# State-space and pooling mixer block with gating, output projection, layer norm

A Trainium2 kernel in Tile, and a series of changes to it. Each change is traced through the code, then its result is given.

The kernel transposes 2048 prompt rows and 8 sample rows into `xT` as high and low parts, and `proj` multiplies them by split weights in 24 matmuls per chunk. A state-space branch (`params`, `tables`, `ssm_task`) and a windowed-mean branch (`pool_in`, `pool_diff`, `pool_gate`) feed a gated stage, an output projection and a layer norm. Generators queued on `line` fix, while the kernel is built, how the branches interleave, and `manual_schedule` keeps TensorE, ScalarE, VectorE and Pool in that written order. Tile supplies the semaphores and gives each tag `bufs` slots, and Python `Lock` objects such as `l_aux` and `l_wst` keep two generators off the same single slot. The branches hand their results to the last stage through DRAM tiles such as `y_d`, `gs_d` and `mp_d`.

## The inputs

The reference program's inputs, by name, type and shape:

~~~text
x_prompt: float32 [1, 2048, 1024]
x_sample: float32 [8, 1, 1024]
state_ssm_re: float32 [1, 8, 32, 64]
state_ssm_im: float32 [1, 8, 32, 64]
state_pool: float32 [1, 8, 15, 512]
w_in: float32 [1, 1024, 2048]
ssm_lambda_re: float32 [1, 32, 64]
ssm_lambda_im: float32 [1, 32, 64]
ssm_log_dt: float32 [1, 32]
ssm_b_re: float32 [1, 32, 64, 16]
ssm_b_im: float32 [1, 32, 64, 16]
ssm_c_re: float32 [1, 32, 16, 64]
ssm_c_im: float32 [1, 32, 16, 64]
ssm_d: float32 [1, 512]
glu_w: float32 [1, 512, 512]
glu_b: float32 [1, 512]
pool_w: float32 [1, 4, 128, 128]
pool_scale: float32 [1, 512]
w_out: float32 [1, 1024, 1024]
ln_g: float32 [1, 1024]
ln_b: float32 [1, 1024]
~~~

## The kernel

This version passes the check below. Parts that the changes do not touch are left out, as marked.

~~~python
import math
from contextlib import ExitStack
import concourse.bass as bass
import concourse.tile as tile
from concourse import mybir
from concourse.masks import make_identity
from concourse._compat import with_exitstack
F32 = mybir.dt.float32
F32R = mybir.dt.float32r
I32 = mybir.dt.int32
AF = mybir.ActivationFunctionType
ALU = mybir.AluOpType
PSUM = bass.MemoryType.PSUM
DRAM = bass.MemoryType.DRAM
P = 128
D = 1024
SEQ = 2048
NB = 8
KT = 8
T = 8
NCK = SEQ // T
GP = 16
NST = 64
CH = 16
WINDOWS = (2, 4, 8, 16)
BUF = 15
ALPHA = 2.0 ** 0.25
EPS = 1e-5
MAGIC = 12582912.0
# ... lines 30 to 35 left out
NG = 4
HC = NCK // 4
CHUNKS_U = ((0, 256, 0), (256, 256, 0), (512, 512, 0), (1024, 512, 0), (1536, 256, 0), (1792, 256, NB))
CHUNKS = ((0, 512, 0), (512, 512, 0), (1024, 512, 0), (1536, 256, 0), (1792, 256, NB))
HL = ((0, 0), (0, 1), (1, 0))
class Line:
    def __init__(self):
        self.t = 0.0
        self.tasks = []
    def add(self, gen, delay=0.0):
        self.tasks.append([self.t + delay, gen])
        return gen
    def go(self, dt):
        self.t += dt
        self.run()
    def run(self):
        while True:
            ready = [x for x in self.tasks if x[0] <= self.t]
            if not ready:
                return
            x = min(ready, key=lambda y: y[0])
            self.step(x)
    def step(self, x):
        try:
            x[0] = max(x[0], self.t) + next(x[1])
        except StopIteration:
            self.tasks.remove(x)
    def finish(self, gen):
        while any(x[1] is gen for x in self.tasks):
            self.t = max(self.t, min(x[0] for x in self.tasks))
            self.run()
    def drain(self):
        while self.tasks:
            self.t = max(self.t, min(x[0] for x in self.tasks))
            self.run()
class Lock:
    def __init__(self):
        self.held = False
    def get(self):
        while self.held:
            yield 0.2
        self.held = True
    def free(self):
        self.held = False
# ... lines 80 to 87 left out
):
    nc = tc.nc
    E = mybir.EngineType
# ... lines 91 to 93 left out
    V, S, G = nc.vector, nc.scalar, nc.gpsimd
    line = Line()
    l_aux, l_wst, l_df, l_diff = Lock(), Lock(), Lock(), Lock()
    const = ctx.enter_context(tc.tile_pool(name="const", bufs=1))
    big = ctx.enter_context(tc.tile_pool(name="big", bufs=1))
    wpool = ctx.enter_context(tc.tile_pool(name="wpool", bufs=3))
    wst = ctx.enter_context(tc.tile_pool(name="wstage", bufs=1))
    dram = ctx.enter_context(tc.tile_pool(name="dram", bufs=1, space=DRAM))
    mm = ctx.enter_context(tc.tile_pool(name="mm", bufs=3, space=PSUM))
    ax = ctx.enter_context(tc.tile_pool(name="ax", bufs=1, space=PSUM))
    prs = ExitStack()
    pr = prs.enter_context(tc.tile_pool(name="pr", bufs=2, space=PSUM))
    def bank(name):
        return mm.tile([P, 512], F32, tag="bank", name=name)
    def aux(name):
        return ax.tile([P, 512], F32, tag="aux", name=name)
    def pair(name):
        return pr.tile([P, 2, 512], F32, tag="pair", name=name)
    u_d = dram.tile([T, 512, NCK], F32, name="u_d")
    y_d = dram.tile([T, 512, NCK], F32, name="y_d")
    gs_d = dram.tile([4, P, SEQ + NB], F32, name="gs_d")
    mp_d = dram.tile([4, P, SEQ + NB], F32, name="mp_d")
    wt_d = dram.tile([8, 2, CH, GP, 2, P], F32, name="wt_d")
    sw_d = dram.tile([GP, P, 2, 2, P], F32, name="sw_d")
    qw_d = dram.tile([2, NST, 2, GP, 2, P], F32, name="qw_d")
    tb_d = dram.tile([GP, P, 2, HC], F32, name="tb_d")
    def transpose(out, in_, n):
        nc.tensor.transpose(out, in_, ident[:n, :n])
    def tt(out, a, b, op, eng=None):
        (eng or V).tensor_tensor(out=out, in0=a, in1=b, op=op)
    def sub_hi(src, hi, lo, eng=None):
        tt(lo, src, hi.bitcast(F32), ALU.subtract, eng)
    def split(src, hi, lo, eng=None):
        S.copy(out=hi, in_=src)
        sub_hi(src, hi, lo, eng)
    def cmul(out, a, z, m1, m2, sh, eng=None):
        tt(m1, a, z[0].to_broadcast(sh), ALU.mult, eng)
        tt(m2, a, z[1].to_broadcast(sh), ALU.mult, eng)
        tt(out[:, 0], m1[:, 0], m2[:, 1], ALU.subtract, eng)
        tt(out[:, 1], m1[:, 1], m2[:, 0], ALU.add, eng)
    xT = [[big.tile([P, KT, 1024 + NB * h], F32R, tag=f"x{a}{h}", name=f"x{a}{h}") for h in range(2)] for a in "hl"]
    def xcols(a, k, t0, n):
        h = t0 // 1024
        return xT[a][h][:, k, t0 - 1024 * h:t0 - 1024 * h + n]
    wtiles, ready, shared = {}, {}, {}
    def load_w(src, key, pool=None, tag="wst"):
        st = (pool or wst).tile([P, KT * P], F32, tag=tag, name=f"wst_{key}")
        k = src.shape[0] // P
        dma(out=st.rearrange("p (k c) -> p k c", k=k), in_=src.rearrange("(k p) c -> p k c", p=P))
        return st
    def split_w(st, key, eng=None):
        w = wpool.tile([P, 2, KT * P], F32R, tag="w", name=f"w_{key}")
        split(st, w[:, 0], w[:, 1], eng)
        wtiles[key] = w
    def w_task(src, key, delay=4.0):
        yield from l_wst.get()
        st = load_w(src, key)
        yield delay
        split_w(st, key)
        l_wst.free()
    def w_in_task(m, delay=4.0):
        return w_task(wi[:, P * m:P * m + P], m, delay)
    def proj(m, c):
        t0, n, s = c
        n += s
        ps = bank(f"pj{m}_{t0}")
        w = wtiles[m].rearrange("p a (k c) -> p a k c", k=KT)
        for i, (k, a, b) in enumerate([(k, 0, b) for k in range(KT) for b in range(2)] + [(k, 1, 0) for k in range(KT)]):
            nc.tensor.matmul(out=ps[:, :n], lhsT=w[:, a, k], rhs=xcols(b, k, t0, n), start=(i == 0), stop=(i == 23))
            if i % 3 == 2:
                line.go(3 * n / 2400.0)
        return ps
    ident = const.tile([P, P], F32, name="ident")
    us = const.tile([P, 4, NB], F32, name="us")
    ysum = const.tile([CH, 32, NB], F32, name="ysum")
    yss = const.tile([P, 4, NB], F32, name="yss")
    hs0 = const.tile([P, 2, NB, GP], F32, name="hs0")
    hsh = const.tile([P, 2, NB, GP], F32, name="hsh")
    bus = const.tile([P, 2, NB, GP], F32, name="bus")
    fin = const.tile([P, 2, GP], F32, name="fin")
    a1 = const.tile([P, 2, GP], F32, name="a1")
    r8 = const.tile([P, GP], F32, name="r8")
    gbT = const.tile([P, 8], F32, name="gbT")
    z7 = const.tile([P, 3, GP], F32, name="z7")
    def params(tmp, prod):
        nat = prod.tile([GP, 3, P], F32, tag="s1", name="nat")
        dt0 = tmp.tile([GP, 2], F32, name="dt0")
        nd = tmp.tile([GP, 32], F32, name="nd")
        ng = prod.tile([8, P], F32, tag="kf", name="ng")
# ... lines 183 to 189 left out
        bbar = tmp.tile([P, 2, GP, CH], F32, name="bbar")
# ... lines 191 to 193 left out
        for i, c in enumerate((c_re, c_im)):
            cn = prod.tile([P, 4, 2, NST], F32, tag=f"p{i + 1}", name=f"cn{i}")
# ... lines 196 to 207 left out
        lam = tmp.tile([P, 3, GP], F32, name="lam")
        V.tensor_copy(lam.rearrange("p a g -> p (a g)"), ps[:, 0:48])
        dT = tmp.tile([32, GP], F32, name="dT")
# ... lines 211 to 214 left out
        cc = tmp.tile([P, 2, GP, CH], F32, name="cc")
# ... lines 216 to 225 left out
        srt = prod.tile([P, 4, P], F32, tag="hl", name="srt")
# ... lines 227 to 231 left out
        def expo(out, z, shape, nm):
            zc, kf, r, acc = (tmp.tile(shape, F32, name=f"e{nm}{i}") for i in range(4))
            V.tensor_scalar(out=zc, in0=z, scalar1=88.0, scalar2=-87.0, op0=ALU.min, op1=ALU.max)
            V.tensor_scalar(out=kf, in0=zc, scalar1=LOG2E, scalar2=MAGIC, op0=ALU.mult, op1=ALU.add)
            V.tensor_scalar(out=kf, in0=kf, scalar1=MAGIC, scalar2=None, op0=ALU.subtract)
            V.scalar_tensor_tensor(out=r, in0=kf, scalar=-LN2_HI, in1=zc, op0=ALU.mult, op1=ALU.add)
            V.scalar_tensor_tensor(out=r, in0=kf, scalar=-LN2_LO, in1=r, op0=ALU.mult, op1=ALU.add)
            yield 1.0
            V.tensor_scalar(out=acc, in0=r, scalar1=1.0 / 5040, scalar2=None, op0=ALU.mult)
            for c in (1.0 / 720, 1.0 / 120, 1.0 / 24, 1.0 / 6, 0.5, 1.0):
                V.scalar_tensor_tensor(out=acc, in0=acc, scalar=c, in1=r, op0=ALU.add, op1=ALU.mult)
            sc = tmp.tile(shape, I32, name=f"e{nm}s")
            V.tensor_scalar(out=sc, in0=kf, scalar1=127.0, scalar2=8388608.0, op0=ALU.add, op1=ALU.mult)
            V.scalar_tensor_tensor(out=out, in0=acc, scalar=1.0, in1=sc.bitcast(F32), op0=ALU.add, op1=ALU.mult)
            yield 2.0
        dt = tmp.tile([P, GP], F32, name="dt")
        yield from expo(dt, lam[:, 2], [P, GP], "d")
        z2 = tmp.tile([P, 2, GP], F32, name="z2")
        tt(z2[:, 0], lam[:, 0], dt, ALU.mult)
        V.tensor_scalar(out=z2[:, 1], in0=z2[:, 0], scalar1=float(T), scalar2=None, op0=ALU.mult)
        mags = tmp.tile([P, 2, GP], F32, name="mags")
        yield from expo(mags, z2, [P, 2, GP], "m")
        V.tensor_copy(r8, mags[:, 1])
        th = tmp.tile([P, GP], F32, name="th")
        tt(th, lam[:, 1], dt, ALU.mult)
        mul = tmp.tile([P, 8], F32, name="mul")
# ... lines 258 to 260 left out
        X, kk, hf, acc = (tmp.tile(sh, F32, name=f"tr{i}") for i in range(4))
        r2, sgn = kk, hf
        zs = tmp.tile([P, 2, 8, GP], F32, name="zs")
        tt(X, th.unsqueeze(1).to_broadcast(sh), mul.unsqueeze(2).to_broadcast(sh), ALU.mult)
        V.tensor_scalar(out=kk, in0=X, scalar1=1.0 / math.pi, scalar2=MAGIC, op0=ALU.mult, op1=ALU.add)
        V.tensor_scalar(out=kk, in0=kk, scalar1=MAGIC, scalar2=None, op0=ALU.subtract)
        for c in (PI_1, PI_2, PI_3):
            V.scalar_tensor_tensor(out=X, in0=kk, scalar=-c, in1=X, op0=ALU.mult, op1=ALU.add)
        V.tensor_scalar(out=hf, in0=kk, scalar1=0.5, scalar2=MAGIC, op0=ALU.mult, op1=ALU.add)
        V.tensor_scalar(out=hf, in0=hf, scalar1=MAGIC, scalar2=None, op0=ALU.subtract)
        V.scalar_tensor_tensor(out=hf, in0=hf, scalar=-2.0, in1=kk, op0=ALU.mult, op1=ALU.add)
        yield 2.5
        tt(hf, hf, hf, ALU.mult)
        V.tensor_scalar(out=sgn, in0=hf, scalar1=-2.0, scalar2=1.0, op0=ALU.mult, op1=ALU.add)
        tt(r2, X, X, ALU.mult)
        V.tensor_scalar(out=acc, in0=r2, scalar1=1.0 / math.factorial(13), scalar2=None, op0=ALU.mult)
        for i in (11, 9, 7, 5, 3):
            V.scalar_tensor_tensor(out=acc, in0=acc, scalar=(-1.0) ** (i // 2) / math.factorial(i), in1=r2, op0=ALU.add, op1=ALU.mult)
        V.scalar_tensor_tensor(out=acc, in0=acc, scalar=1.0, in1=X, op0=ALU.add, op1=ALU.mult)
        tt(zs[:, 1], acc, sgn, ALU.mult)
        yield 2.5
        V.tensor_scalar(out=acc, in0=r2, scalar1=-1.0 / math.factorial(14), scalar2=None, op0=ALU.mult)
        for i in (12, 10, 8, 6, 4, 2):
            V.scalar_tensor_tensor(out=acc, in0=acc, scalar=(-1.0) ** (i // 2) / math.factorial(i), in1=r2, op0=ALU.add, op1=ALU.mult)
        V.scalar_tensor_tensor(out=zs[:, 0], in0=acc, scalar=1.0, in1=sgn, op0=ALU.add, op1=ALU.mult)
        yield 2.5
        for i in range(2):
            tt(a1[:, i], mags[:, 0], zs[:, i, 0], ALU.mult)
        yield from l_aux.get()
        ps = aux("ps_h0")
        for i in range(2):
# ... lines 292 to 296 left out
        pw = tmp.tile([P, 2, GP, 9], F32, name="pw")
# ... lines 298 to 301 left out
        for n in (1, 2, 4):
            m1 = tmp.tile([P, 2, GP, 4], F32, tag="tr0", name="pm1")
            m2 = tmp.tile([P, 2, GP, 4], F32, tag="tr1", name="pm2")
# ... lines 305 to 308 left out
        prv = [tmp.tile([P, GP, 8], F32, tag=f"tr{2 + c}", name=f"prv{c}") for c in range(2)]
# ... lines 310 to 312 left out
        den, nr, q0, q1, t0, t1 = (tmp.tile([P, GP], F32, name=f"q{i}") for i in range(6))
# ... lines 314 to 327 left out
        m1 = prod.tile([P, 2, GP, CH], F32, tag="p1", name="bm1")
        m2 = prod.tile([P, 2, GP, CH], F32, tag="p2", name="bm2")
        cmul(bbar, bbar, [q.unsqueeze(1).unsqueeze(3) for q in (q0, q1)], m1, m2, [P, 2, GP, CH])
        yield 2.0
        mask = tmp.tile([32, CH], F32, name="mask")
        tt(mask, ident[:32, 0:16], ident[:32, 16:32], ALU.add)
        diag = tmp.tile([32, 2, CH], F32, name="diag")
        z = prod.tile([P, 512], F32R, tag="hl", name="wzero")
# ... lines 336 to 346 left out
        def q_products(g0):
            g2 = slice(g0, g0 + N2)
            bd = prod.tile([P, 2, N2, 2, CH], F32, tag="bd", name="bd", bufs=2)
# ... lines 350 to 352 left out
            T1 = prod.tile([P, 2, N2, 9, CH], F32, tag="p1", name="qp1")
            T2 = prod.tile([P, 2, N2, 9, CH], F32, tag="p2", name="qp2")
# ... lines 355 to 359 left out
            Q = prod.tile([P, 2, N2, 9, CH], F32, tag="p3", name="qq", bufs=2)
# ... lines 361 to 366 left out
        for g0 in range(0, GP, N2):
# ... lines 368 to 372 left out
            if g0 % NG == 0:
                kv = tmp.tile([32, NG, 2, P], F32R, tag="kv", name=f"kv{g0}")
            S1 = prod.tile([P, 2, N2, 8, CH], F32, tag="s1", name="sp1")
            S2 = prod.tile([P, 2, N2, 8, CH], F32, tag="s2", name="sp2")
# ... lines 377 to 399 left out
            kf = prod.tile([32, N2, 8, CH], F32, tag="kf", name="kf")
            S.copy(out=kf.rearrange("p g t c -> p (g t c)"), in_=ps[:32, 0, 0:N2 * P])
            sv = prod.tile([P, 4, 2, P], F32R, tag="hl", name="sv")
# ... lines 403 to 410 left out
            QH = tabs[0].tile([P, 2, N2, 2, P], F32R, tag="qh", name="qh")
# ... lines 412 to 420 left out
    def tables():
        while "table" not in ready or "x" not in ready:
            yield 0.5
        zs = shared["zs"]
        for q in range(4):
            tb = tabs[0].tile([P, 2, 4, HC], F32, tag="tb", name=f"tb{q}")
            V.memset(tb[:, 0, :, 0:1], 1.0)
            V.memset(tb[:, 1, :, 0:1], 0.0)
            for lv in range(6):
                n = 2 ** lv
                mt = tabs[0].tile([P, 2, 2, 128], F32, tag="mt", name="mt")
                mv = [mt[:, i, :, :4 * n].rearrange("p a (g c) -> p a g c", g=4) for i in range(2)]
                cmul(tb[:, :, :, n:2 * n], tb[:, :, :, 0:n],
                     [zs[:, c, 1 + lv, 4 * q:4 * q + 4].unsqueeze(1).unsqueeze(3) for c in range(2)],
                     mv[0], mv[1], [P, 2, 4, n])
                yield (0.8, 0.8, 0.8, 1.0, 1.4, 2.2)[lv]
            for a in range(2):
                dma(out=tb_d[4 * q:4 * q + 4, :, a].rearrange("g p c -> p g c"), in_=tb[:, a])
            yield 7.0
    YS = (0.8, 1.0, 2.0, 4.0, 1.5, 0.5, 0.8)
    PY = (4.0, 3.0, 2.5)
    tabs = []
    make_identity(nc, ident)
    man = ExitStack()
    man.enter_context(tc.manual_schedule(engines={E.PE, E.Activation, E.DVE, E.Pool}))
    gts = ExitStack()
    ga = gts.enter_context(tc.tile_pool(name="ga", bufs=2))
    right, rx = ExitStack(), ExitStack()
    with tc.using_default_side("right"):
        ptmp = right.enter_context(tc.tile_pool(name="ptmp", bufs=1))
        prod = right.enter_context(tc.tile_pool(name="prod", bufs=1))
        xst = rx.enter_context(tc.tile_pool(name="xst", bufs=2))
    xstage = {}
    def load_x(i):
        if i == 2:
            xstage["w"] = wpool.tile([P, 2, D], F32, tag="w", name="xw")
        if i % 4 > 1:
            st = xstage["w"][:, i % 2]
        else:
            st = xst.tile([P, D], F32, tag="x", name=f"xst{i}")
        if i < 16:
            dma(out=st, in_=xp[P * i:P * i + P, :])
        else:
            dma(out=st[:NB], in_=xs)
        xstage[i] = st
    def put_x(i):
        st, n = xstage.pop(i), P if i < 16 else NB
        ps = pair(f"pt{i}")
        pv = ps.rearrange("p a b -> p (a b)").rearrange("p (k t) -> p k t", k=KT)
        for k in range(KT):
            transpose(pv[:, k, :n], st[:n, P * k:P * k + P], n)
        line.t += 0.9
        h, c = (i // 8, P * (i % 8)) if i < 16 else (1, 1024)
        hi, lo = (xT[a][h][:, :, c:c + n] for a in range(2))
        split(pv[:, :, :n], hi, lo)
    def u_tile(m, c):
        t0, n, s = c
        ps = proj(m, c)
        k0, nk = t0 // T, n // T
        ue = ga.tile([P, T, 64], F32, tag="g", name=f"ue{m}_{t0}")
        uv = ue.rearrange("p j k -> p (j k)")[:, :n].rearrange("p (j k) -> p j k", j=T)
        S.copy(out=uv, in_=ps[:, :n].rearrange("p (k j) -> p j k", j=T))
        dma(out=u_d[:, P * m:P * m + P, k0:k0 + nk].rearrange("j c k -> c j k"), in_=uv)
        if s:
            S.copy(out=us[:, m], in_=ps[:, n:n + s])
    load_x(0)
    load_x(1)
    st0 = load_w(wi[:, 0:P], 0)
    par = line.add(params(ptmp, prod))
    line.step(line.tasks[-1])
    load_x(2)
    load_x(3)
    st1 = load_w(wi[:, P:2 * P], 1, prod, "hl")
    put_x(0)
    load_x(4)
    put_x(1)
    load_x(5)
    split_w(st0, 0, G)
    put_x(2)
    load_x(6)
    split_w(st1, 1, G)
    line.t = 0.0
    tab = line.add(tables(), 10.0)
    def x_task():
        for i in range(3, 17):
            put_x(i)
            if i + 4 < 17:
                load_x(i + 4)
            done.append(i)
            yield 2.3
        rx.close()
        with tc.using_default_side("right"):
            tabs.append(rx.enter_context(tc.tile_pool(name="tabs", bufs=1)))
        ready["x"] = True
    done = [2]
    xg = line.add(x_task(), 0.8)
    def need_x(i):
        while not done or done[-1] < i:
            for x in line.tasks:
                if x[1] is xg:
                    line.step(x)
                    break
# ... lines 523 to 531 left out
    for i, c in enumerate(CHUNKS):
        u_tile(2, c)
        if i == 0:
            line.finish(w3)
    line.add(w_in_task(4, 3.0))
    for i, c in enumerate(CHUNKS):
        u_tile(3, c)
    w5 = line.add(w_in_task(5))
    sc_ = {}
    def ssm_setup():
        with tc.using_default_side("right"):
            sc = right.enter_context(tc.tile_pool(name="sc", bufs=1))
        sc_["ut"] = ut = sc.tile([P, 2, 272], F32, name="ut")
        sc_["uz"] = uz = sc.tile([P, 4, 8, 2, NB], F32, name="uz")
        sc_["hf"] = hf = sc.tile([P, 2, 265], F32, name="hf")
        sc_["sc"] = sc
        G.memset(uz, 0.0)
        G.memset(hf[:, :, 8:9], 0.0)
        for q in range(8):
            for i, r in ((0, 0), (1, 112)):
                dma(out=uz[r:r + CH, :, q, i], in_=us[CH * q:CH * q + CH])
    def ssm_load(gp):
        sc, ut, uz = sc_["sc"], sc_["ut"], sc_["uz"]
        wt = sc.tile([P, 2, 2, P], F32R, tag="wt", name=f"wt{gp}")
        ws = sc.tile([P, 2, 2, P], F32R, tag="ws", name=f"ws{gp}")
        tb = sc.tile([P, 2, HC], F32, tag="tb", name=f"tbl{gp}", bufs=2)
        for c in range(2):
            g = 2 * gp + c
            dma(out=ut[:, c, 8:264], in_=u_d[:, CH * g:CH * g + CH, :])
        dma(out=ws.bitcast(F32), in_=sw_d[gp])
        dma(out=tb, in_=tb_d[gp])
        for c in range(2):
            dma(out=wt[:, c].bitcast(F32), in_=wt_d[:, c, :, gp].rearrange("j c h o -> j c (h o)"))
        for i, o in ((0, 0), (1, 264)):
            G.tensor_copy(out=ut[:, :, o:o + NB], in_=uz[:, gp // 4, 2 * (gp % 4):2 * (gp % 4) + 2, i])
        loaded[gp] = wt, ws, tb
    loaded = {}
    def ssm_s(gp):
        wt, ws, tb, uh = loaded[gp]
        ps = pair(f"s{gp}")
        for c in range(2):
            for i, (a, b) in enumerate(HL):
                nc.tensor.matmul(out=ps[:, c, 0:264], lhsT=ws[:, c, a], rhs=uh[:, b, c, 8:272], start=(i == 0), stop=(i == 2))
        line.t += 0.66
        return ps
    def ssm_uh(gp):
        ut = sc_["ut"]
        uh = sc_["sc"].tile([P, 2, 2, 272], F32R, tag="uh", name=f"uh{gp}")
        split(ut, uh[:, 0], uh[:, 1], G)
        loaded[gp] += (uh,)
    def ssm_out(gp, py, hh, wq):
        for c in range(2):
            for i, (a, b) in enumerate(HL):
                nc.tensor.matmul(out=py[:, c, 0:264], lhsT=wq[:, c, a], rhs=hh[:, b, c], start=False, stop=(i == 2))
        line.t += 0.66
        yt = sc_["sc"].tile([P, 2, 264], F32, tag="yt", name=f"yt{gp}")
        S.activation(out=yt, in_=py[:, :, 0:264], func=AF.Gelu_apprx_tanh)
        for c in range(2):
            g = 2 * gp + c
            dma(out=y_d[:, CH * g:CH * g + CH, :], in_=yt[:, c, 8:264])
        G.tensor_copy(out=ysum[:, 2 * gp:2 * gp + 2], in_=yt[0:CH, :, 0:8])
    def ssm_task():
        while any(x[1] in (par, tab) for x in line.tasks):
            yield 0.5
        rx.close()
        right.close()
        ssm_setup()
        sc, ut, hf = sc_["sc"], sc_["ut"], sc_["hf"]
        ssm_load(0)
        yield 14.0
        ssm_uh(0)
        yield 2.5
        ps = ssm_s(0)
        yield 1.5
        prev = None
        sh = [P, 2, NCK // HC, HC]
        p0, p1 = slice(0, 64), slice(64, 128)
        for gp in range(GP):
            wt, ws, tb, uh = loaded.pop(gp)
            SP = sc.tile([P, 2, 264], F32, tag="SP", name=f"SP{gp}")
            for c in range(2):
                for a in range(2):
                    S.copy(out=SP[64 * c:64 * c + 64, a], in_=ps[64 * a:64 * a + 64, c, 0:264])
            cosb, sinb = (tb[:, i].unsqueeze(1).unsqueeze(1).to_broadcast(sh) for i in range(2))
            B = sc.tile([P, 2, NCK], F32, tag="B", name=f"B{gp}")
            A = SP[:, :, 0:NCK]
# ... lines 618 to 625 left out
            for h in range(NCK // HC):
                ini = [0.0, 0.0]
                if h:
                    e = B4[:, :, h - 1, HC - 1:HC]
                    it = sc.tile([P, 2, 1], F32, tag="ini", name=f"ini{gp}_{h}", bufs=2)
# ... lines 631 to 637 left out
            if prev:
                yield YS[1]
                ssm_out(*prev)
            yield YS[2]
            py = pair(f"y{gp}")
            for c in range(2):
# ... lines 644 to 648 left out
            wq = sc.tile([P, 2, 2, P], F32R, tag="wq", name=f"wq{gp}")
            for c in range(2):
                for a in range(2):
                    dma(out=wq[64 * a:64 * a + 64, c].bitcast(F32), in_=qw_d[c, :, a, gp])
            yield YS[3]
            tt(A4, B4, cosb, ALU.mult)
            tt(B4, B4, sinb, ALU.mult)
            o = [hf[64 * a:64 * a + 64, c, 9:265] for c in range(2) for a in range(2)]
            tt(o[0], A[p0, 0], B[p0, 1], ALU.subtract, G)
            tt(o[1], A[p0, 1], B[p0, 0], ALU.add)
            tt(o[2], A[p1, 0], B[p1, 1], ALU.subtract)
            tt(o[3], A[p1, 1], B[p1, 0], ALU.add)
            S.copy(out=hf[:, :, 0:8], in_=hsh[:, :, :, gp])
            if gp + 1 < GP:
                ssm_uh(gp + 1)
            yield YS[4]
            hh = sc.tile([P, 2, 2, 264], F32R, tag="hh", name=f"hh{gp}")
            split(hf[:, :, 0:264], hh[:, 0], hh[:, 1])
            S.copy(out=fin[:, :, gp:gp + 1], in_=hf[:, :, 264:265])
            prev = gp, py, hh, wq
            if gp + 1 < GP:
                yield YS[5]
                ps = ssm_s(gp + 1)
                yield YS[6]
        yield 3.0
        ssm_out(*prev)
    def ssm_end():
        for q in range(8):
            dma(out=yss[CH * q:CH * q + CH], in_=ysum.rearrange("c (m q) b -> c m q b", q=8)[:, :, q])
        yield 1.0
        m1 = ga.tile([P, 2, NB, GP], F32, tag="g", name="hm1")
        m2 = gt.tile([P, 2, NB, GP], F32, tag="ws", name="hm2")
        hsn = gt.tile([P, 2, NB, GP], F32, tag="pc", name="hsn")
        cmul(hsn, hs0, [a1[:, c].unsqueeze(1).unsqueeze(1) for c in range(2)], m1, m2, [P, 2, NB, GP], G)
        tt(hsn, hsn, bus, ALU.add, G)
        yield 8.0
        yield from l_aux.get()
        ps = aux("ps_fin")
        for a in range(2):
            transpose(ps[:, P * a:P * a + P], hsn[:, a].rearrange("p b g -> p (b g)"), P)
            transpose(ps[:16, 256 + P * a:256 + P * a + P], fin[:, a], P)
        yield 1.0
        hout = gt.tile([P, 2, P], F32, tag="ws", name="hout")
        fout = gt.tile([GP, 2, P], F32, tag="pc", name="fout")
        S.copy(out=hout.rearrange("p a c -> p (a c)"), in_=ps[:, 0:256])
        S.copy(out=fout.rearrange("p a c -> p (a c)"), in_=ps[:16, 256:512])
        l_aux.free()
        for a, o, f in ((0, o_re_s, o_re_p), (1, o_im_s, o_im_p)):
            dma(out=o[0].rearrange("b (a c) n -> (b a) (c n)", c=2), in_=hout[:, a])
            dma(out=f[0, 0].rearrange("(a c) n -> a c n", c=2),
                in_=fout[:, :, NST * a:NST * a + NST])
    def jm(ap):
        return ap.rearrange("p (k j) -> p j k", j=T)
    def silu2(ps, n, s, name):
        g = ga.tile([P, 512], F32, tag="g", name=f"g{name}")
        S.activation(out=g[:, :n].rearrange("p (j k) -> p j k", j=T), in_=jm(ps[:, :n]), func=AF.Tanh, scale=0.5)
        V.scalar_tensor_tensor(out=g[:, :n], in0=g[:, :n], scalar=1.0, in1=jm(ps[:, :n]), op0=ALU.add, op1=ALU.mult)
        if s:
            o = g[:, n:n + s]
            S.activation(out=o, in_=ps[:, n:n + s], func=AF.Tanh, scale=0.5)
            V.scalar_tensor_tensor(out=o, in0=o, scalar=1.0, in1=ps[:, n:n + s], op0=ALU.add, op1=ALU.mult)
        return g
    def gate(m, c):
        t0, n, s = c
        g = silu2(proj(4 + m, c), n, s, f"{m}_{t0}")
        dma(out=gs_d[m, :, t0:t0 + n + s], in_=g[:, :n + s])
    def pool_setup():
# ... lines 716 to 718 left out
        sp = gt.tile([120, 512], F32, tag="pc", name="sp")
# ... lines 720 to 731 left out
    def pool_in(gi, c):
        t0, n, s = c
        ps = proj(8 + gi, c)
        pc = gt.tile([P, 16 + 512], F32, tag="pc", name=f"pc{gi}_{t0}")
        if t0 == 0:
            G.memset(pc[:, 0:16], 0.0)
        else:
            pt, pn = pcs[gi]
            G.tensor_copy(out=pc[:, 0:16], in_=pt[:, pn:pn + 16])
        S.copy(out=pc[:, 16:16 + n + s], in_=ps[:, :n + s])
        pcs[gi] = (pc, n)
        return line.add(pool_diff(gi, c, pc), 0.1)
    dfs, gps = {}, {}
    def pool_diff(gi, c, pc):
        t0, n, s = c
        w = WINDOWS[gi]
        yield from l_diff.get()
        cur, d = pc, 1
        while d < w:
            nx = gt.tile([P, 16 + 512], F32, tag="ws", name=f"ws{gi}_{t0}_{d}")
            lo = 2 * d - 1
            tt(nx[:, lo:16 + n], cur[:, lo:16 + n], cur[:, lo - d:16 + n - d], ALU.add, G)
            cur, d = nx, 2 * d
        yield 2.5 + 2.0 * (len(bin(w)) - 3)
        yield from l_df.get()
        df = gt.tile([P, 512], F32, tag="df", name=f"df{gi}_{t0}", bufs=1)
        V.scalar_tensor_tensor(out=df[:, :n], in0=cur[:, 16:16 + n], scalar=1.0 / w, in1=pc[:, 16:16 + n],
                               op0=ALU.mult, op1=ALU.subtract)
        if t0 == 0:
            tt(df[:, 0:w - 1], cur[:, 16:15 + w], rcnt[:, 0:w - 1], ALU.mult)
            tt(df[:, 0:w - 1], df[:, 0:w - 1], pc[:, 16:15 + w], ALU.subtract)
        if s:
            ss = gt.tile([P, NB], F32, tag="ss", name=f"ss{gi}")
            tt(ss, sps[:, gi], pc[:, 16 + n:16 + n + s], ALU.add)
            V.scalar_tensor_tensor(out=df[:, n:n + s], in0=ss, scalar=1.0 / w, in1=pc[:, 16 + n:16 + n + s],
                                   op0=ALU.mult, op1=ALU.subtract)
            yield from l_aux.get()
            pq = aux(f"pq{gi}")
            transpose(pq[0:23, 0:P], pc[:, 1 + n:24 + n], P)
            pe = gt.tile([23, P], F32, tag="pe", name=f"pe{gi}", bufs=1)
            S.copy(out=pe, in_=pq[0:23, 0:P])
            l_aux.free()
            dma(out=o_pool_p[0, 0, :, P * gi:P * gi + P], in_=pe[0:15])
            dma(out=o_pool_s[0, :, 14, P * gi:P * gi + P], in_=pe[15:23])
        l_diff.free()
        dfs[gi, t0] = df
    def pool_gate(gi, c, df):
        t0, n, s = c
        g = silu2(proj(12 + gi, c), n, s, f"p{gi}_{t0}")
        while (gi, t0) not in dfs:
            yield 0.2
        df = dfs.pop((gi, t0))
        yield from l_aux.get()
        pm = aux(f"pm{gi}_{t0}")
        nc.tensor.matmul(out=pm[:, :n + s], lhsT=pw_sb[:, gi], rhs=df[:, :n + s], start=True, stop=True)
        l_df.free()
        line.t += 0.86 * n / 512
        yield 1.0
        sl = gbT[:, 4 + gi:5 + gi]
        V.scalar_tensor_tensor(out=g[:, :n], in0=jm(pm[:, :n]), scalar=sl, in1=g[:, :n], op0=ALU.mult, op1=ALU.mult)
        if s:
            V.scalar_tensor_tensor(out=g[:, n:n + s], in0=pm[:, n:n + s], scalar=sl, in1=g[:, n:n + s],
                                   op0=ALU.mult, op1=ALU.mult)
        l_aux.free()
        dma(out=mp_d[gi, :, t0:t0 + n + s], in_=g[:, :n + s])
    def step_now(gen):
        try:
            line.add(gen, next(gen))
        except StopIteration:
            pass
    sg = line.add(ssm_task(), 0.5)
    gt = pw_sb = rcnt = sps = None
    for m in range(4):
        if m == 3:
            gt = gts.enter_context(tc.tile_pool(name="gt", bufs=2))
            pw_sb = gt.tile([P, 4, P], F32, name="pw_sb", bufs=1)
            rcnt = gt.tile([P, 16], F32, name="rcnt", bufs=1)
            sps = gt.tile([P, 4, NB], F32, name="sps", bufs=1)
            line.add(pool_setup(), 0.0)
        nxt = (6, 7, 8, 12)[m]
        for i, c in enumerate(CHUNKS):
            gate(m, c)
            if i == 0:
                if m == 0:
                    line.finish(w5)
                wn = line.add(w_in_task(nxt))
        line.finish(wn)
    def pool_pair(gi, hook):
        todo = []
        for i, c in enumerate(CHUNKS):
            d = pool_in(gi, c)
            todo.append((c, d))
            hook(i, 0)
            if i >= 1:
                step_now(pool_gate(gi, *todo.pop(0)))
                hook(i - 1, 1)
        step_now(pool_gate(gi, *todo.pop(0)))
        hook(4, 1)
    for gi in range(3):
        ws_ = []
        def hook(i, part):
            if (i, part) == (0, 0):
                ws_.append(line.add(w_in_task(9 + gi)))
            if (i, part) == (4, 0):
                ws_.append(line.add(w_in_task(13 + gi)))
        pool_pair(gi, hook)
        for w_ in ws_:
            line.finish(w_)
    line.finish(sg)
    line.finish(line.add(ssm_end()))
    right.close()
    with tc.using_default_side("right"):
        yp = right.enter_context(tc.tile_pool(name="yp", bufs=1))
    KO = (4, 5, 6, 7, 0, 1, 2, 3)
    woT = {}
    pre = {}
    def wo_view(k):
        return woT[k // 4][:, k % 4]
    BO = (0, 3, 4, 1, 2)
    def prep(ck):
        t0, n0, s = CHUNKS[BO[ck]]
        n = n0 + s
        k0, nk = t0 // T, n0 // T
        yt = yp.tile([P, 4, 512], F32, tag="y", name=f"y{ck}")
        yh = yp.tile([P, 2, 4, 512], F32R, tag="yhl", name=f"yh{ck}")
        for m in range(4):
            dma(out=yt[:, m, :n0].rearrange("p (j k) -> p j k", j=T),
                in_=y_d[:, P * m:P * m + P, k0:k0 + nk].rearrange("j c k -> c j k"))
        yield 7.0
        for m in range(4):
            if s:
                G.tensor_copy(out=yt[:, m, n0:n], in_=yss[:, m])
            split(yt[:, m, :n], yh[:, 0, m, :n], yh[:, 1, m, :n])
            yield 0.7
        pre[ck] = yt, yh
    mixes = {}
    def prep_pool(ck):
        t0, n, s = CHUNKS[BO[ck]]
        n += s
        mix = mixes[ck]
        for m in range(0, 4, 2):
            yield from l_wst.get()
            mp = wst.tile([P, 2, 512], F32, tag="wst", name=f"mp{ck}_{m}")
            dma(out=mp[:, :, :n], in_=mp_d[m:m + 2, :, t0:t0 + n].rearrange("m p c -> p m c"))
            yield 5.0
            for i in range(2):
                split(mp[:, i, :n], mix[:, 0, 4 + m + i, :n], mix[:, 1, 4 + m + i, :n], G)
                yield 1.3
            l_wst.free()
    def new_mix(ck):
        mixes[ck] = big.tile([P, 2, KT, 512], F32R, tag=f"xl{1 - ck % 2}", name=f"mix{ck}")
    def wo_load(h):
        dma(out=stage[0][:, 0:4], in_=wo[512 * h:512 * h + 512, :].rearrange("(k p) c -> p k c", p=P))
    def wo_split(h):
        woT[h] = w = big.tile([P, KT // 2, 2, D], F32R, tag=f"xh{1 - h}", name=f"wo{h}")
        for k in range(4):
            split(stage[0][:, k], w[:, k, 0], w[:, k, 1], G if k % 2 else V)
            yield 1.5
    def wo_a():
        stage.append(big.tile([P, 6, D], F32, tag="xl0", name="stage"))
        wo_load(1)
        dma(out=stage[0][:, 4:6].rearrange("p a (m c) -> p a m c", m=2),
            in_=mp_d[:, :, 0:512].rearrange("(a m) p c -> p a m c", m=2))
        yield 9.0
        yield from wo_split(1)
        yield 1.5
        wo_load(0)
    def mix_a():
        for m in range(4):
            split(stage[0][:, 4 + m // 2, 512 * (m % 2):512 * (m % 2) + 512],
                  mixes[0][:, 0, 4 + m, :], mixes[0][:, 1, 4 + m, :], G if m % 2 else V)
            yield 1.0
    stage = []
    tasks = {}
    def hook(i, part):
        if (i, part) == (0, 0):
            tasks["y"] = line.add(prep(0))
            tasks["g0"] = line.add(w_task(glu_w[0][:, 0:256], "g0"))
        if (i, part) == (1, 1):
            line.finish(tasks["g0"])
            tasks["woa"] = line.add(wo_a())
        if (i, part) == (4, 1):
            tasks["g1"] = line.add(w_task(glu_w[0][:, 256:512], "g1", 3.0))
    pool_pair(3, hook)
    line.finish(tasks["y"])
    line.drain()
    gts.close()
    prs.close()
    po = ctx.enter_context(tc.tile_pool(name="po", bufs=4, space=PSUM))
    xo = ctx.enter_context(tc.tile_pool(name="xo", bufs=2))
    gb = wpool.tile([P, 2, D], F32, tag="w", name="gb")
    dma(out=gb[:, 0], in_=ln_g[0].partition_broadcast(P))
    dma(out=gb[:, 1], in_=ln_b[0].partition_broadcast(P))
    mhalf = xo.tile([P, 1], F32, name="mhalf", bufs=1)
    G.memset(mhalf, -0.5)
    def glu_tail(ck, m, ps, gs, yt):
        n = CHUNKS[BO[ck]][1] + CHUNKS[BO[ck]][2]
        mix = mixes[ck]
        th = xo.tile([P, 512], F32, tag="sg", name=f"sg{ck}_{m}")
        S.activation(out=th[:, :n], in_=ps[:, :n], func=AF.Tanh, scale=0.5, bias=gbT[:, m:m + 1])
        yield 0.5
        V.scalar_tensor_tensor(out=th[:, :n], in0=th[:, :n], scalar=1.0, in1=yt[:, m, :n], op0=ALU.add, op1=ALU.mult)
        V.scalar_tensor_tensor(out=gs[:, :n], in0=th[:, :n], scalar=0.25, in1=gs[:, :n], op0=ALU.mult, op1=ALU.mult)
        yield 1.0
        split(gs[:, :n], mix[:, 0, m, :n], mix[:, 1, m, :n])
    def glu_chunk(ck):
        t0, n, s = CHUNKS[BO[ck]]
        n += s
        yt, yh = pre.pop(ck)
        last = None
        for m in range(4):
            gs = yp.tile([P, 512], F32, tag="gs", name=f"gs{ck}_{m}", bufs=2)
            dma(out=gs[:, :n], in_=gs_d[m, :, t0:t0 + n])
            ps = bank(f"z{ck}_{m}")
            w = wtiles[f"g{m // 2}"].rearrange("p a (k c) -> p a k c", k=4)
            i = 0
            for k in range(4):
                for a, b in HL:
                    nc.tensor.matmul(out=ps[:, :n], lhsT=w[:, a, k, P * (m % 2):P * (m % 2) + P],
                                     rhs=yh[:, b, k, :n], start=(i == 0), stop=(i == 11))
                    i += 1
                line.go(3 * n / 2400.0)
            last = line.add(glu_tail(ck, m, ps, gs, yt), 0.0)
        return last
    def ln_half(xt, ps, st, n, h):
        c = slice(512 * h, 512 * h + 512)
        V.scalar_tensor_tensor(out=xt[:n, c], in0=xt[:n, c], scalar=ALPHA, in1=ps[:n], op0=ALU.mult, op1=ALU.add)
        V.bn_stats(out=st[:n, h], in_=xt[:n, c])
    def ln_tail(xt, st, n, yout, nm, end):
        mv = xo.tile([P, 3], F32, tag="mv", name=f"mv{nm}")
# ... lines 962 to 985 left out
    def out_tile(mix, c0, n, xin, yout, nm, end=False):
        xt = xo.tile([P, D], F32, tag="x", name=f"xr{nm}", bufs=3)
        for j in range(len(xin)):
            dma(out=xt[j * n // len(xin):(j + 1) * n // len(xin)], in_=xin[j])
        st = xo.tile([P, 2, 6], F32, tag="st", name=f"st{nm}")
        for h in range(2):
            ps = po.tile([P, 512], F32, tag="o", name=f"o{nm}_{h}")
            i = 0
            for k in KO:
                for a, b in HL:
                    nc.tensor.matmul(out=ps[:n], lhsT=mix[:, a, k, c0:c0 + n],
                                     rhs=wo_view(k)[:, b, 512 * h:512 * h + 512], start=(i == 0), stop=(i == 23))
                    i += 1
                line.go(3 * 512 / 2400.0)
            ln_half(xt, ps, st, n, h)
        line.add(ln_tail(xt, st, n, yout, nm, end), 0.0)
# ... lines 1002 to 1004 left out
    wb = line.add(wo_split(0))
    mb = line.add(mix_a(), 0.5)
    gl = glu_chunk(0)
    line.finish(wb)
    line.finish(mb)
    line.finish(gl)
    for ck, (t0, n, s) in enumerate(CHUNKS[i] for i in BO):
        k0, nk = t0 // T, n // T
        nj = P // nk
        nt = n // P
        more = ck + 1 < len(CHUNKS)
        if more:
            new_mix(ck + 1)
            py_ = line.add(prep(ck + 1))
            pp = line.add(prep_pool(ck + 1), 1.0)
        mix = mixes.pop(ck)
        if s:
            out_tile(mix, n, s, [xs], [y_sample.rearrange("b l d -> (b l) d")], "s")
        for i in range(nt):
            xin, yout = ([v[j, k0:k0 + nk, :] for j in range(nj * i, nj * i + nj)] for v in (xpv, ypv))
            out_tile(mix, P * i, P, xin, yout, f"{ck}_{i}", not more and i == nt - 1)
            if more and i == nt // 2 - 1:
                line.finish(py_)
                line.finish(pp)
                gl = glu_chunk(ck + 1)
        if more:
            line.finish(gl)
    line.drain()
    man.close()
    right.close()
_INS = ["x_prompt", "x_sample", "state_ssm_re", "state_ssm_im", "state_pool", "w_in",
        "ssm_lambda_re", "ssm_lambda_im", "ssm_log_dt", "ssm_b_re", "ssm_b_im", "ssm_c_re", "ssm_c_im",
        "ssm_d", "glu_w", "glu_b", "pool_w", "pool_scale", "w_out", "ln_g", "ln_b"]
_OUTS = [((1, 2048, 1024), "float32"), ((8, 1, 1024), "float32"),
         ((1, 1, 32, 64), "float32"), ((1, 1, 32, 64), "float32"), ((1, 1, 15, 512), "float32"),
         ((1, 8, 32, 64), "float32"), ((1, 8, 32, 64), "float32"), ((1, 8, 15, 512), "float32")]
def kernel(**inputs):
# ... lines 1042 to 1046 left out
    for name in _INS:
        a = _np.ascontiguousarray(inputs[name])
        arrays[f"in_{name}_dram"] = a
        args.append(nc.dram_tensor(f"in_{name}_dram", a.shape, mybir.dt.from_np(a.dtype), kind="ExternalInput").ap())
    for i, (shape, dtype) in enumerate(_OUTS):
        dt = mybir.dt.from_np(_np.dtype(dtype))
        args.append(nc.dram_tensor(f"out_{i}_dram", shape, dt, kind="ExternalOutput").ap())
# ... lines 1054 to 1058 left out
~~~

## The check

Each version is built for the chip and then run in the instruction-level simulator with its race detector on. The run must end, and the outputs must be finite and agree with the reference within bounds. A version can fail by a data race (a PSUM bank conflict among them), a semaphore race, a deadlock, NaN or inf, wrong values, a read of memory that it has not written, or a refusal by the build. The simulator fills memory that was never written with NaN and refuses most reads of bytes that still belong to an earlier tile. Tile gives a tile its slot at its first write; tiles of one tag take their slots in the order in which the code first writes them, while other ready work may be reordered; a deadlock over slots is found when the kernel is built.

## Change 1, to the kernel above

~~~diff
--- before.py
+++ after.py
@@ -111,6 +111,7 @@
         return pr.tile([P, 2, 512], F32, tag="pair", name=name)
     u_d = dram.tile([T, 512, NCK], F32, name="u_d")
     y_d = dram.tile([T, 512, NCK], F32, name="y_d")
+    us_d = dram.tile([P, 4, NB], F32, name="us_d")
     gs_d = dram.tile([4, P, SEQ + NB], F32, name="gs_d")
     mp_d = dram.tile([4, P, SEQ + NB], F32, name="mp_d")
     wt_d = dram.tile([8, 2, CH, GP, 2, P], F32, name="wt_d")
@@ -236,10 +237,11 @@
             V.tensor_scalar(out=kf, in0=kf, scalar1=MAGIC, scalar2=None, op0=ALU.subtract)
             V.scalar_tensor_tensor(out=r, in0=kf, scalar=-LN2_HI, in1=zc, op0=ALU.mult, op1=ALU.add)
             V.scalar_tensor_tensor(out=r, in0=kf, scalar=-LN2_LO, in1=r, op0=ALU.mult, op1=ALU.add)
-            yield 1.0
+            yield 1.5
             V.tensor_scalar(out=acc, in0=r, scalar1=1.0 / 5040, scalar2=None, op0=ALU.mult)
             for c in (1.0 / 720, 1.0 / 120, 1.0 / 24, 1.0 / 6, 0.5, 1.0):
                 V.scalar_tensor_tensor(out=acc, in0=acc, scalar=c, in1=r, op0=ALU.add, op1=ALU.mult)
+            yield 1.5
             sc = tmp.tile(shape, I32, name=f"e{nm}s")
             V.tensor_scalar(out=sc, in0=kf, scalar1=127.0, scalar2=8388608.0, op0=ALU.add, op1=ALU.mult)
             V.scalar_tensor_tensor(out=out, in0=acc, scalar=1.0, in1=sc.bitcast(F32), op0=ALU.add, op1=ALU.mult)
@@ -264,8 +266,10 @@
         tt(X, th.unsqueeze(1).to_broadcast(sh), mul.unsqueeze(2).to_broadcast(sh), ALU.mult)
         V.tensor_scalar(out=kk, in0=X, scalar1=1.0 / math.pi, scalar2=MAGIC, op0=ALU.mult, op1=ALU.add)
         V.tensor_scalar(out=kk, in0=kk, scalar1=MAGIC, scalar2=None, op0=ALU.subtract)
+        yield 1.0
         for c in (PI_1, PI_2, PI_3):
             V.scalar_tensor_tensor(out=X, in0=kk, scalar=-c, in1=X, op0=ALU.mult, op1=ALU.add)
+        yield 1.0
         V.tensor_scalar(out=hf, in0=kk, scalar1=0.5, scalar2=MAGIC, op0=ALU.mult, op1=ALU.add)
         V.tensor_scalar(out=hf, in0=hf, scalar1=MAGIC, scalar2=None, op0=ALU.subtract)
         V.scalar_tensor_tensor(out=hf, in0=hf, scalar=-2.0, in1=kk, op0=ALU.mult, op1=ALU.add)
@@ -275,12 +279,16 @@
         tt(r2, X, X, ALU.mult)
         V.tensor_scalar(out=acc, in0=r2, scalar1=1.0 / math.factorial(13), scalar2=None, op0=ALU.mult)
         for i in (11, 9, 7, 5, 3):
+            if i == 7:
+                yield 1.3
             V.scalar_tensor_tensor(out=acc, in0=acc, scalar=(-1.0) ** (i // 2) / math.factorial(i), in1=r2, op0=ALU.add, op1=ALU.mult)
         V.scalar_tensor_tensor(out=acc, in0=acc, scalar=1.0, in1=X, op0=ALU.add, op1=ALU.mult)
         tt(zs[:, 1], acc, sgn, ALU.mult)
         yield 2.5
         V.tensor_scalar(out=acc, in0=r2, scalar1=-1.0 / math.factorial(14), scalar2=None, op0=ALU.mult)
         for i in (12, 10, 8, 6, 4, 2):
+            if i == 6:
+                yield 1.3
             V.scalar_tensor_tensor(out=acc, in0=acc, scalar=(-1.0) ** (i // 2) / math.factorial(i), in1=r2, op0=ALU.add, op1=ALU.mult)
         V.scalar_tensor_tensor(out=zs[:, 0], in0=acc, scalar=1.0, in1=sgn, op0=ALU.add, op1=ALU.mult)
         yield 2.5
@@ -438,7 +446,7 @@
                 dma(out=tb_d[4 * q:4 * q + 4, :, a].rearrange("g p c -> p g c"), in_=tb[:, a])
             yield 7.0
     YS = (0.8, 1.0, 2.0, 4.0, 1.5, 0.5, 0.8)
-    PY = (4.0, 3.0, 2.5)
+    PY = (3.5, 2.5, 2.0)
     tabs = []
     make_identity(nc, ident)
     man = ExitStack()
@@ -483,23 +491,23 @@
         dma(out=u_d[:, P * m:P * m + P, k0:k0 + nk].rearrange("j c k -> c j k"), in_=uv)
         if s:
             S.copy(out=us[:, m], in_=ps[:, n:n + s])
+    PD = 0.5
     load_x(0)
     load_x(1)
     st0 = load_w(wi[:, 0:P], 0)
-    par = line.add(params(ptmp, prod))
-    line.step(line.tasks[-1])
     load_x(2)
     load_x(3)
     st1 = load_w(wi[:, P:2 * P], 1, prod, "hl")
     put_x(0)
     load_x(4)
+    split_w(st0, 0)
     put_x(1)
     load_x(5)
-    split_w(st0, 0, G)
     put_x(2)
     load_x(6)
     split_w(st1, 1, G)
     line.t = 0.0
+    par = line.add(params(ptmp, prod), PD)
     tab = line.add(tables(), 10.0)
     def x_task():
         for i in range(3, 17):
~~~

This change queues `params` after the first weight splits instead of stepping it before `load_x(2)`, moves `split_w(st0, 0)` earlier and off Pool, adds yields inside `params`, shortens `PY`, and declares `us_d`. Two things are to be checked: whether `st1` has its last read issued before `srt` needs the `hl` slot, and whether `acc`, `kf`, `kk` and `hf` keep their values across the new yields.

`st1 = load_w(wi[:, P:2 * P], 1, prod, "hl")` is the first tile of tag `hl`, and `prod` has `bufs=1`. Its two readers are in `split_w(st1, 1, G)`: a ScalarE copy and a Pool subtract. Both are issued before `line.t = 0.0`, while `par = line.add(params(ptmp, prod), PD)` stands after it and only appends to `tasks`. The readers wait for the load of `st1` and a `w` slot; `xw`, `w_0` and `w_1` fill exactly the three slots of `wpool`. So `hl` comes free through work issued ahead of all of `params`, `srt` included.

One `params` generator now exists, and `kf` and `acc` of `expo` carry tags of their own for "d" and "m". During the new yields other tasks write no tile of `ptmp`, which the printed code hands to `params` alone. VectorE keeps written order: every read of `kk` precedes `tt(r2, X, X, ALU.mult)`, which overwrites it, and `hf` is squared before `sgn` replaces it. `pm1`, `pm2` and `prv` take `tr0` to `tr3` only after `zs[:, 0]` is written, so each value survives its pause.

Verdict: it passes the check.

Result: the version passed the check.

## Change 2, on top of change 1

~~~diff
--- before.py
+++ after.py
@@ -279,8 +279,6 @@
         tt(r2, X, X, ALU.mult)
         V.tensor_scalar(out=acc, in0=r2, scalar1=1.0 / math.factorial(13), scalar2=None, op0=ALU.mult)
         for i in (11, 9, 7, 5, 3):
-            if i == 7:
-                yield 1.3
             V.scalar_tensor_tensor(out=acc, in0=acc, scalar=(-1.0) ** (i // 2) / math.factorial(i), in1=r2, op0=ALU.add, op1=ALU.mult)
         V.scalar_tensor_tensor(out=acc, in0=acc, scalar=1.0, in1=X, op0=ALU.add, op1=ALU.mult)
         tt(zs[:, 1], acc, sgn, ALU.mult)
@@ -495,14 +493,16 @@
     load_x(0)
     load_x(1)
     st0 = load_w(wi[:, 0:P], 0)
+    par = line.add(params(ptmp, prod))
+    line.step(line.tasks[-1])
     load_x(2)
     load_x(3)
     st1 = load_w(wi[:, P:2 * P], 1, prod, "hl")
     put_x(0)
     load_x(4)
-    split_w(st0, 0)
     put_x(1)
     load_x(5)
+    split_w(st0, 0, G)
     put_x(2)
     load_x(6)
     split_w(st1, 1, G)
~~~

This change adds a `line.add(params(ptmp, prod))` with an immediate step before `load_x(2)`, returns `split_w(st0, 0, G)` to after `load_x(5)`, and drops one yield in the sine loop. Two things are to be checked: whether `st1` and `srt` share the `hl` slot without a circular wait, and whether each `bufs=1` tile of `params` is requested again only after its previous holder's last access is issued.

`split_w(st1, 1, G)` issues both reads of `st1`, a ScalarE copy and a Pool subtract, before `line.t = 0.0`. They wait for the load and for one of three `w` slots, so `st1` gives `hl` back without needing `srt`.

The diff adds `par = line.add(params(ptmp, prod))` and leaves `par = line.add(params(ptmp, prod), PD)` standing further down. Rebinding `par` removes nothing from `line.tasks`, so two generators run the same body, the second starting at 0.5. `ptmp` has `bufs=1`, so both share one slot for `lam`, as for `bbar`. The first generator fills `lam` with `V.tensor_copy` and reads it again as late as `tt(th, lam[:, 1], dt, ALU.mult)`. Two `expo` calls lie between, each pausing 1.5 + 1.5 + 2.0, in all 10.0 units. The second generator goes through the same yields from 0.5 on, so its copy into `lam` is issued inside that stretch.

Both stand on VectorE, which `manual_schedule` keeps in written order. The second copy waits for the only `lam` slot, the slot waits for the first generator's remaining reads, and those reads stand behind the copy. VectorE stops there for good.

Verdict: it deadlocks.

Result: the version deadlocked.

~~~text
DeadlockException: Deadlock detected!
Tile mul_659 (needed by I-660, InstMemset from kernel.py::261) is waiting for a slot of tag 'mul' (without tag= or offset=, a tile's tag is its name) of pool 'ptmp' (bufs=1); all of that tag's slots are held by mul_639.
Tile bbar_228 (needed by I-229, InstDMACopy from kernel.py::193) is waiting for a slot of tag 'bbar' (without tag= or offset=, a tile's tag is its name) of pool 'ptmp' (bufs=1); all of that tag's slots are held by bbar_218.
Tile cn0_231 (needed by I-232, InstDMACopy from kernel.py::198) is waiting for a slot of tag 'p1' of pool 'prod' (bufs=1); all of that tag's slots are held by cn0_221.
Tile cn1_234 (needed by I-235, InstDMACopy from kernel.py::198) is waiting for a slot of tag 'p2' of pool 'prod' (bufs=1); all of that tag's slots are held by cn1_224.
[cut]
~~~

## Change 3, on top of change 1

This one passes the check and is taken as given; later changes start from it.

~~~diff
--- before.py
+++ after.py
@@ -136,7 +136,7 @@
     def xcols(a, k, t0, n):
         h = t0 // 1024
         return xT[a][h][:, k, t0 - 1024 * h:t0 - 1024 * h + n]
-    wtiles, ready, shared = {}, {}, {}
+    wtiles, wpend, ready, shared = {}, {}, {}, {}
     def load_w(src, key, pool=None, tag="wst"):
         st = (pool or wst).tile([P, KT * P], F32, tag=tag, name=f"wst_{key}")
         k = src.shape[0] // P
@@ -153,10 +153,13 @@
         split_w(st, key)
         l_wst.free()
     def w_in_task(m, delay=4.0):
-        return w_task(wi[:, P * m:P * m + P], m, delay)
+        wpend[m] = w_task(wi[:, P * m:P * m + P], m, delay)
+        return wpend[m]
     def proj(m, c):
         t0, n, s = c
         n += s
+        if m in wpend:
+            line.finish(wpend.pop(m))
         ps = bank(f"pj{m}_{t0}")
         w = wtiles[m].rearrange("p a (k c) -> p a k c", k=KT)
         for i, (k, a, b) in enumerate([(k, 0, b) for k in range(KT) for b in range(2)] + [(k, 1, 0) for k in range(KT)]):
@@ -445,7 +448,7 @@
             for a in range(2):
                 dma(out=tb_d[4 * q:4 * q + 4, :, a].rearrange("g p c -> p g c"), in_=tb[:, a])
             yield 7.0
-    YS = (0.8, 1.0, 2.0, 4.0, 1.5, 0.5, 0.8)
+    YS = (0.8, 1.0, 2.0, 3.5, 1.5, 0.5, 0.8, 1.0)
     PY = (3.5, 2.5, 2.0)
     tabs = []
     make_identity(nc, ident)
@@ -555,9 +558,9 @@
         sc_["sc"] = sc
         G.memset(uz, 0.0)
         G.memset(hf[:, :, 8:9], 0.0)
-        for q in range(8):
-            for i, r in ((0, 0), (1, 112)):
-                dma(out=uz[r:r + CH, :, q, i], in_=us[CH * q:CH * q + CH])
+        dma(out=us_d, in_=us)
+        for i, r in ((0, 0), (1, 112)):
+            dma(out=uz[r:r + CH, :, :, i], in_=us_d.rearrange("(q c) m b -> c m q b", q=8))
     def ssm_load(gp):
         sc, ut, uz = sc_["sc"], sc_["ut"], sc_["uz"]
         wt = sc.tile([P, 2, 2, P], F32R, tag="wt", name=f"wt{gp}")
@@ -684,9 +687,10 @@
         for q in range(8):
             dma(out=yss[CH * q:CH * q + CH], in_=ysum.rearrange("c (m q) b -> c m q b", q=8)[:, :, q])
         yield 1.0
-        m1 = ga.tile([P, 2, NB, GP], F32, tag="g", name="hm1")
-        m2 = gt.tile([P, 2, NB, GP], F32, tag="ws", name="hm2")
-        hsn = gt.tile([P, 2, NB, GP], F32, tag="pc", name="hsn")
+        sc = sc_["sc"]
+        m1 = sc.tile([P, 2, NB, GP], F32, tag="SP", name="hm1")
+        m2 = sc.tile([P, 2, NB, GP], F32, tag="B", name="hm2")
+        hsn = sc.tile([P, 2, NB, GP], F32, tag="yt", name="hsn")
         cmul(hsn, hs0, [a1[:, c].unsqueeze(1).unsqueeze(1) for c in range(2)], m1, m2, [P, 2, NB, GP], G)
         tt(hsn, hsn, bus, ALU.add, G)
         yield 8.0
@@ -696,8 +700,8 @@
             transpose(ps[:, P * a:P * a + P], hsn[:, a].rearrange("p b g -> p (b g)"), P)
             transpose(ps[:16, 256 + P * a:256 + P * a + P], fin[:, a], P)
         yield 1.0
-        hout = gt.tile([P, 2, P], F32, tag="ws", name="hout")
-        fout = gt.tile([GP, 2, P], F32, tag="pc", name="fout")
+        hout = sc.tile([P, 2, P], F32, tag="SP", name="hout")
+        fout = sc.tile([GP, 2, P], F32, tag="B", name="fout")
         S.copy(out=hout.rearrange("p a c -> p (a c)"), in_=ps[:, 0:256])
         S.copy(out=fout.rearrange("p a c -> p (a c)"), in_=ps[:16, 256:512])
         l_aux.free()
@@ -760,7 +764,7 @@
             lo = 2 * d - 1
             tt(nx[:, lo:16 + n], cur[:, lo:16 + n], cur[:, lo - d:16 + n - d], ALU.add, G)
             cur, d = nx, 2 * d
-        yield 2.5 + 2.0 * (len(bin(w)) - 3)
+        yield 1.5 + 1.3 * (len(bin(w)) - 3) * n / 512
         yield from l_df.get()
         df = gt.tile([P, 512], F32, tag="df", name=f"df{gi}_{t0}", bufs=1)
         V.scalar_tensor_tensor(out=df[:, :n], in0=cur[:, 16:16 + n], scalar=1.0 / w, in1=pc[:, 16:16 + n],
@@ -782,6 +786,7 @@
             dma(out=o_pool_p[0, 0, :, P * gi:P * gi + P], in_=pe[0:15])
             dma(out=o_pool_s[0, :, 14, P * gi:P * gi + P], in_=pe[15:23])
         l_diff.free()
+        yield 1.2
         dfs[gi, t0] = df
     def pool_gate(gi, c, df):
         t0, n, s = c
@@ -836,20 +841,22 @@
         step_now(pool_gate(gi, *todo.pop(0)))
         hook(4, 1)
     for gi in range(3):
-        ws_ = []
         def hook(i, part):
             if (i, part) == (0, 0):
-                ws_.append(line.add(w_in_task(9 + gi)))
+                line.add(w_in_task(9 + gi))
             if (i, part) == (4, 0):
-                ws_.append(line.add(w_in_task(13 + gi)))
+                line.add(w_in_task(13 + gi))
         pool_pair(gi, hook)
-        for w_ in ws_:
-            line.finish(w_)
-    line.finish(sg)
-    line.finish(line.add(ssm_end()))
-    right.close()
-    with tc.using_default_side("right"):
-        yp = right.enter_context(tc.tile_pool(name="yp", bufs=1))
+    def ssm_tail():
+        nonlocal yp
+        while any(x[1] is sg for x in line.tasks):
+            yield 0.5
+        yield from ssm_end()
+        right.close()
+        with tc.using_default_side("right"):
+            yp = right.enter_context(tc.tile_pool(name="yp", bufs=1))
+        yield from prep(0)
+    yp = None
     KO = (4, 5, 6, 7, 0, 1, 2, 3)
     woT = {}
     pre = {}
@@ -913,7 +920,7 @@
     tasks = {}
     def hook(i, part):
         if (i, part) == (0, 0):
-            tasks["y"] = line.add(prep(0))
+            tasks["y"] = line.add(ssm_tail())
             tasks["g0"] = line.add(w_task(glu_w[0][:, 0:256], "g0"))
         if (i, part) == (1, 1):
             line.finish(tasks["g0"])
@@ -1013,6 +1020,7 @@
     wb = line.add(wo_split(0))
     mb = line.add(mix_a(), 0.5)
     gl = glu_chunk(0)
+    preps = {1: line.add(prep(1), 3.0)}
     line.finish(wb)
     line.finish(mb)
     line.finish(gl)
@@ -1023,7 +1031,6 @@
         more = ck + 1 < len(CHUNKS)
         if more:
             new_mix(ck + 1)
-            py_ = line.add(prep(ck + 1))
             pp = line.add(prep_pool(ck + 1), 1.0)
         mix = mixes.pop(ck)
         if s:
@@ -1032,9 +1039,11 @@
             xin, yout = ([v[j, k0:k0 + nk, :] for j in range(nj * i, nj * i + nj)] for v in (xpv, ypv))
             out_tile(mix, P * i, P, xin, yout, f"{ck}_{i}", not more and i == nt - 1)
             if more and i == nt // 2 - 1:
-                line.finish(py_)
+                line.finish(preps.pop(ck + 1))
                 line.finish(pp)
                 gl = glu_chunk(ck + 1)
+                if ck + 2 < len(CHUNKS):
+                    preps[ck + 2] = line.add(prep(ck + 2), 3.0)
         if more:
             line.finish(gl)
     line.drain()
~~~

## Change 4, on top of change 3

~~~diff
--- before.py
+++ after.py
@@ -609,7 +609,7 @@
         ssm_setup()
         sc, ut, hf = sc_["sc"], sc_["ut"], sc_["hf"]
         ssm_load(0)
-        yield 14.0
+        yield 12.0
         ssm_uh(0)
         yield 2.5
         ps = ssm_s(0)
@@ -662,6 +662,9 @@
                 for a in range(2):
                     dma(out=wq[64 * a:64 * a + 64, c].bitcast(F32), in_=qw_d[c, :, a, gp])
             yield YS[3]
+            if gp + 1 < GP:
+                ssm_uh(gp + 1)
+            yield YS[7]
             tt(A4, B4, cosb, ALU.mult)
             tt(B4, B4, sinb, ALU.mult)
             o = [hf[64 * a:64 * a + 64, c, 9:265] for c in range(2) for a in range(2)]
@@ -670,8 +673,6 @@
             tt(o[2], A[p1, 0], B[p1, 1], ALU.subtract)
             tt(o[3], A[p1, 1], B[p1, 0], ALU.add)
             S.copy(out=hf[:, :, 0:8], in_=hsh[:, :, :, gp])
-            if gp + 1 < GP:
-                ssm_uh(gp + 1)
             yield YS[4]
             hh = sc.tile([P, 2, 2, 264], F32R, tag="hh", name=f"hh{gp}")
             split(hf[:, :, 0:264], hh[:, 0], hh[:, 1])
@@ -700,8 +701,8 @@
             transpose(ps[:, P * a:P * a + P], hsn[:, a].rearrange("p b g -> p (b g)"), P)
             transpose(ps[:16, 256 + P * a:256 + P * a + P], fin[:, a], P)
         yield 1.0
-        hout = sc.tile([P, 2, P], F32, tag="SP", name="hout")
-        fout = sc.tile([GP, 2, P], F32, tag="B", name="fout")
+        hout = gt.tile([P, 2, P], F32, tag="ws", name="hout")
+        fout = gt.tile([GP, 2, P], F32, tag="pc", name="fout")
         S.copy(out=hout.rearrange("p a c -> p (a c)"), in_=ps[:, 0:256])
         S.copy(out=fout.rearrange("p a c -> p (a c)"), in_=ps[:16, 256:512])
         l_aux.free()
~~~

This change issues `ssm_uh(gp + 1)` before the `A4`/`B4` products, shortens the first wait, and moves `hout` and `fout` from `sc` to the `ws` and `pc` tags of `gt`. Two things are to be checked: whether `loaded[gp + 1]` and the `uh` slot are available at the earlier call, and whether `hout` and `fout` get slots without waiting on `pool_pair(3)` work that needs `ps_fin` released.

Between the new place of `ssm_uh(gp + 1)` and the old one stand the `A4`/`B4` products, four `tt(o[...])` and a copy into `hf`. None is an `ssm_load`, so `loaded[gp + 1]` is filled by the new place too. Past `yield YS[3]` nothing reads the old `uh`, so all reads of the old tile are issued before its single slot is asked for.

The `nx` sums in `pool_diff` run without a yield and under `l_diff`, so at any pause at most one `ws` tile has a read left; the second slot serves `hout`. `fout` needs the slot of the next-to-last `pc`. For w = 16 and 512 columns its last read in `pool_diff` is issued 6.7 units after that starts; the read also needs `l_df`, which the `pool_gate` of the chunk before frees after a `proj` of at most 5.12 units. `ssm_tail` starts at hook (0, 0), and 1.0 + 8.0 + 1.0 units pass before `fout`, which covers the first chunk. Later `pool_in` calls come at least 7.68 units apart, which covers the others. `hsn` stays in `sc`, and the DMAs reading `hout` and `fout` are issued at once, so both slots return.

Verdict: it passes the check.

Result: the version passed the check.
